# A change to a kernel

A Trainium2 kernel in raw Bass for eight cores. Each change is traced through the code before it is run; then its result is given, and at the end why.

## The inputs

From the reference program:

~~~python
D_MODEL = 1024
BATCH = 2
SEQ = 8192
DEPTH = 2
MIX_WIDTH = D_MODEL
HEAD_DIM = 64
ATTN_HEADS = 8
ATTN_KV_HEADS = 2
ATTN_REP = ATTN_HEADS // ATTN_KV_HEADS
ATTN_WIDTH = ATTN_HEADS * HEAD_DIM
KV_WIDTH = ATTN_KV_HEADS * HEAD_DIM
WINDOW = 128
BLOCK = 128
ATTN_SCALE = HEAD_DIM ** -0.5
GMLP_HEADS = 4
GMLP_WIDTH = GMLP_HEADS * HEAD_DIM
CHUNK = 128
POOL_GROUPS = 4
POOL_GROUP_DIM = 64
POOL_WIDTH = POOL_GROUPS * POOL_GROUP_DIM
POOL_WINDOWS = (2, 4, 8, 16)
IN_WIDTH = ATTN_WIDTH + 2 * KV_WIDTH + 2 * GMLP_WIDTH + POOL_WIDTH
D_FF = 2816
EPS = 1e-6
kernel_name = "hybrid_macaron_swa_gmlp_pool"
def setup_inputs(seed: int = 0) -> dict:
    key = jax.random.key(seed)
    ks = jax.random.split(key, 24)
    f32 = jnp.float32
    def nrm(k, shape, scale):
        return jax.random.normal(k, shape, f32) * scale
    def gain(k, shape):
        return 1.0 + 0.02 * jax.random.normal(k, shape, f32)
    return {
        "x": jax.random.normal(ks[0], (BATCH, SEQ, D_MODEL), f32),
        "ffn1_norm": gain(ks[1], (DEPTH, D_MODEL)),
        "ffn1_w_gate": nrm(ks[2], (DEPTH, D_MODEL, D_FF), D_MODEL ** -0.5),
        "ffn1_w_up": nrm(ks[3], (DEPTH, D_MODEL, D_FF), D_MODEL ** -0.5),
        "ffn1_w_down": nrm(ks[4], (DEPTH, D_FF, D_MODEL), D_FF ** -0.5),
        "mix_norm": gain(ks[5], (DEPTH, D_MODEL)),
        "w_in": nrm(ks[6], (DEPTH, D_MODEL, IN_WIDTH), D_MODEL ** -0.5),
        "attn_sinks": nrm(ks[7], (DEPTH, ATTN_HEADS), 0.5),
        "gmlp_v_norm": gain(ks[8], (DEPTH, GMLP_WIDTH)),
        "gmlp_w_s": nrm(ks[9], (DEPTH, GMLP_HEADS, CHUNK, CHUNK), CHUNK ** -0.5),
        "gmlp_b": gain(ks[10], (DEPTH, GMLP_HEADS, CHUNK)),
        "pool_w": nrm(ks[11], (DEPTH, POOL_GROUPS, POOL_GROUP_DIM, POOL_GROUP_DIM), POOL_GROUP_DIM ** -0.5),
        "pool_scale": gain(ks[12], (DEPTH, POOL_WIDTH)),
        "w_out": nrm(ks[13], (DEPTH, MIX_WIDTH, D_MODEL), MIX_WIDTH ** -0.5),
        "ffn2_norm": gain(ks[14], (DEPTH, D_MODEL)),
        "ffn2_w_gate": nrm(ks[15], (DEPTH, D_MODEL, D_FF), D_MODEL ** -0.5),
        "ffn2_w_up": nrm(ks[16], (DEPTH, D_MODEL, D_FF), D_MODEL ** -0.5),
        "ffn2_w_down": nrm(ks[17], (DEPTH, D_FF, D_MODEL), D_FF ** -0.5),
        "final_norm": gain(ks[18], (D_MODEL,)),
    }
~~~

## The kernel

This version passes the check below. Parts that the changes do not touch are left out, as marked.

~~~python
import contextlib
import numpy as np
import concourse.bass as bass
import concourse.mybir as mybir
from concourse.bass_utils import run_bass_kernel_spmd
F32 = mybir.dt.float32
BF16 = mybir.dt.bfloat16
AF = mybir.ActivationFunctionType
ALU = mybir.AluOpType
AX = mybir.AxisListType
ENGS = ("pe", "act", "dve", "pool", "sp")
D = 1024
DFF = 2816
NFC = DFF // 128
DEPTH = 2
SEQ = 8192
BATCH = 2
NCORES = 8
OWN = 2048
HALO = 256
T = OWN + HALO
NB = T // 128
OWNB = HALO // 128
SPLIT = 9
HT = 9 * 128
MXB = 3
MXT = MXB * 128
EPS = 1e-6
QUARTERS = [6, 6, 5, 5]
NCV = 78
HEAD_PERM = [0, 4, 1, 5, 2, 6, 3, 7]
MASKV = -1.0e30
NFRONT = 6
FILLS = 2
SKEW = 2
NWS = 4
NMS = 2
TABLE = {"silu": 18, "tanh": 0, "exp": 0, "gelu": 11, "sqrt": 3}
HAS_TANH = (0, 11, 18)
class Res:
    __slots__ = ("writer", "readers")
    def __init__(self):
        self.writer = None
        self.readers = []
class Handle:
    __slots__ = ("pool", "i", "res", "users", "left", "order")
    def __init__(self, pool):
        self.pool = pool
        self.i = None
        self.res = Res()
        self.users = []
        self.left = 0
class BufPool:
    def __init__(self, n, exclusive=False):
        self.n = n
        self.exclusive = exclusive
        self.cur = [None] * n
        self.sems = None
        self.queue = []
        self.turn = 0
    def new(self):
        return Handle(self)
class Task:
    __slots__ = ("id", "eng", "instrs", "deps", "dur", "cls", "sem", "opens", "handles", "func",
                 "start", "fin", "idx", "val", "nleft", "outs", "nbytes", "lag", "xpose")
class Prog:
    def __init__(self, nc):
        self.nc = nc
        self.tasks = []
        self.n_dma_sem = 0
        self.cls = 1
    def new_dma_sem(self):
        self.n_dma_sem += 1
        return self.n_dma_sem - 1
    def add(self, eng, instrs, dur, rd=(), wr=(), func=None, sem=None, nbytes=0, cls=None, lag=0.0, xpose=False, after=()):
        t = Task()
        t.id = len(self.tasks)
        t.eng, t.instrs, t.dur, t.func, t.sem, t.nbytes = eng, list(instrs), dur, func, sem, nbytes
        t.cls = self.cls if cls is None else cls
        t.lag = lag
        t.xpose = xpose
        t.opens, t.handles = [], []
        deps = set()
        def plain(x, write):
            if isinstance(x, Handle):
                if not x.users:
                    t.opens.append(x)
                    x.order = len(x.pool.queue)
                    x.pool.queue.append(x)
                if t not in x.users:
                    x.users.append(t)
                    t.handles.append(x)
                write = write or x.pool.exclusive
                x = x.res
            if write:
                if x.writer is not None:
                    deps.add(x.writer)
                deps.update(x.readers)
                x.writer = t
                x.readers = []
            else:
                if x.writer is not None:
                    deps.add(x.writer)
                x.readers.append(t)
        for x in rd:
            plain(x, False)
        for x in wr:
            plain(x, True)
        deps.update(after)
        deps.discard(t)
        t.deps = deps
        t.outs = []
        t.start = t.fin = None
        self.tasks.append(t)
        return t
    def schedule(self):
        for t in self.tasks:
            t.nleft = len(t.deps)
            for d in t.deps:
                d.outs.append(t)
# ... lines 121 to 159 left out
        while left:
            pick = None
            for e in ENGS:
                cand = None
                fe = free[e]
                for t in avail[e]:
# ... lines 166 to 169 left out
                    if e in ("pe", "sp"):
                        key = (s, t.cls, t.id)
                    else:
                        key = (s, r, t.id)
# ... lines 174 to 203 left out
            dur = t.dur
            if e == "act" and t.func is not None:
                ok = table in HAS_TANH if t.func == "tanh" else table == TABLE[t.func]
                if not ok:
                    dur += 1.35
                    table = TABLE[t.func]
            t.start = s
            free[e] = s + dur
# ... lines 212 to 235 left out
    def emit(self, finals):
# ... lines 237 to 265 left out
        with contextlib.ExitStack() as st:
            esem = {e: st.enter_context(nc.semaphore("s_" + e)) for e in ENGS if e != "sp"}
            dsem = [st.enter_context(nc.semaphore("d%d" % i)) for i in range(self.n_dma_sem)]
# ... lines 269 to 284 left out
            def _(e):
                run("pe", e)
            @block.scalar
            def _(e):
                run("act", e)
            @block.vector
            def _(e):
                run("dve", e)
            @block.gpsimd
            def _(e):
                run("pool", e)
            @block.sync
            def _(e):
                run("sp", e)
                for t in finals:
                    e.wait_ge(dsem[t.sem], t.val)
def split_tiles(b0, b1, mx=MXB):
    n = b1 - b0
    k = -(-n // mx)
    base, rem = divmod(n, k)
    out = []
    b = b0
    for i in range(k):
        s = base + (1 if i < rem else 0)
        out.append((b, b + s))
        b += s
    return out
def t_mm(*ns):
    return sum(max(n / 2400.0 + 0.0025, 0.056) for n in ns)
def t_act(n, ap=0):
    return 0.19 + 0.093 * ap + n / 1200.0
def t_dve(n):
    return 0.15 + n / 960.0
def t_pool(n):
    return 0.19 + n * 0.0017
def build_program():
    nc = bass.Bass("TRN2", target_bir_lowering=False)
    def din(name, shape):
        return nc.dram_tensor(name, list(shape), F32, kind="ExternalInput").ap()
# ... lines 324 to 335 left out
    out_d = nc.dram_tensor("out", [128, OWN // 128, 8, 128], F32, kind="ExternalOutput").ap()
    with contextlib.ExitStack() as st:
        def sb(name, shape, dt):
            return st.enter_context(nc.sbuf_tensor("s_" + name, list(shape), dt))
        X = sb("X", [128, NB, 8, 128], F32)
        H = sb("H", [128, 8, T], BF16)
        aT = sb("aT", [128, max(QUARTERS), HT], BF16)
        FW = sb("FW", [128, NWS, 2048], BF16)
        MW = sb("MW", [128, NMS, 2048], BF16)
        QT = sb("QT", [128, 4, HT], BF16)
        KP = sb("KP", [128, 2, HT + 128], BF16)
        VP = sb("VP", [128, 10, 2, 128], BF16)
        GUT = sb("GUT", [128, 2, HT], BF16)
        GVN = sb("GVN", [128, 9, 256], BF16)
        PTt = sb("PTt", [128, 1, 16 + MXT], F32)
        dT = sb("dT", [128, 1, MXT], BF16)
        carry = sb("carry", [128, 2, 16], F32)
        Eb = sb("Eb", [128, 2, 2, 256], F32)
        Pm = sb("Pm", [128, 2, 512], BF16)
        PTs = sb("PTs", [128, 8, 4, 128], BF16)
        tgb = sb("tgb", [128, 3, 256], F32)
        stm = sb("stm", [128, 2, MXT], F32)
        sqb = sb("sqb", [128, 2, 2, MXT], BF16)
        accb = sb("accb", [128, 2, MXT], F32)
        smb = sb("smb", [128, 4, 16], F32)
        gst = sb("gst", [128, 16], F32)
        t16 = sb("t16", [128, 16], F32)
        cvec = sb("cvec", [128, NCV], F32)
        nsink = sb("nsink", [128, 16], F32)
        poolc = sb("poolc", [128, 32], F32)
        vng = sb("vng", [128, 256], F32)
        WT = sb("WT", [128, 512], BF16)
        biasB = sb("biasB", [128, 256], F32)
        BD = sb("BD", [128, 256], BF16)
        masks = sb("masks", [128, 512], BF16)
        onesm = sb("onesm", [128, 128], BF16)
        epsc = sb("epsc", [128, 2], F32)
        PS = st.enter_context(nc.psum_tensor("PS", [128, 8, 512], F32))
        P = Prog(nc)
        pF = BufPool(4, exclusive=True)
        pG = BufPool(4, exclusive=True)
        pFW = BufPool(NWS)
        pFW.sems = [P.new_dma_sem() for _ in range(NWS)]
        pMW = BufPool(NMS)
        pMW.sems = [P.new_dma_sem() for _ in range(NMS)]
        pst = BufPool(2)
        psq = BufPool(2)
        pacc = BufPool(1)
        pE = BufPool(2)
        pPm = BufPool(2)
        pPm.sems = [P.new_dma_sem() for _ in range(2)]
        pPTs = BufPool(8)
        ptg = BufPool(3)
        psm = BufPool(4)
        def fb(h):
            return PS[:, h.i, :]
        def gb(h):
            return PS[:, 4 + h.i, :]
        rX = [[Res() for _ in range(8)] for _ in range(NB)]
        rH = [[Res() for _ in range(8)] for _ in range(NB)]
        rA = {}
        rQ, rGU, rKP, rVP, rGV = {}, {}, {}, {}, {}
        rPT = [Res()] * 2
        rdT = [Res()] * 2
        rcar, rgst, rt16 = Res(), Res(), Res()
        def rs(d, *keys):
            out = []
            for k in keys:
                if k not in d:
                    d[k] = Res()
                out.append(d[k])
            return out
        rc, rcb, rks, rcv, reps, rvng, rbias, rWT, rBD, rmk = [Res() for _ in range(10)]
        def I(name, *a, **kw):
            return lambda e: getattr(e, name)(*a, **kw)
        def mm(out, lhsT, rhs, start, stop):
            return lambda e: e.matmul(out(), lhsT=lhsT(), rhs=rhs(), start=start, stop=stop)
        def xs(a0, a1, k):
            return X[:, a0:a1, k, :]
        def tv(ap):
            return ap.rearrange("p (b t) -> p b t", t=128)
        tiles0 = split_tiles(0, SPLIT) + split_tiles(SPLIT, NB)
        loads = []
        xsem = [P.new_dma_sem() for _ in tiles0]
        def load_x(i, k0, k1, after=()):
            b0, b1 = tiles0[i]
            return P.add("sp", [I("dma_start", out=X[:, b0:b1, k0:k1, :], in_=xT_d[:, b0:b1, k0:k1, :])], 0.1,
                         wr=[rX[b][k] for b in range(b0, b1) for k in range(k0, k1)],
                         sem=xsem[i] if k0 == 0 else P.new_dma_sem(), nbytes=512 * (b1 - b0) * 128 * (k1 - k0) * 0.6, after=after)
        P.add("dve", [I("memset", epsc[:, 0:1], EPS)], 0.2, wr=[reps])
        P.add("sp", [I("dma_start", out=cvec[:], in_=cvec_d)], 0.1, wr=[rcv], sem=P.new_dma_sem(), nbytes=40000)
        x0 = [load_x(0, 0, 4), load_x(0, 4, 8)]
        xa = [load_x(i, 0, 8) for i in (1, 2)]
        P.add("dve", [I("memset", onesm[:], 1.0 / D)], 0.2, wr=[rks])
        P.add("act", [lambda e: e.activation(out=epsc[:, 1:2], in_=epsc[:, 0:1], func=AF.Sqrt)], 0.25, rd=[reps], wr=[Res()], func="sqrt", cls=0)
        gate = {1: x0, 2: xa[0:1], 3: xa[1:2]}
        def rest(w3):
            P.add("sp", [
                I("dma_start", out=poolc[:], in_=poolc_d),
            ], 0.1, rd=[rcv], wr=[rc], sem=P.new_dma_sem(), nbytes=20000, after=[w3])
            for i in range(3, len(tiles0)):
                load_x(i, 0, 8, after=[w3])
        def consts_layer(l):
            after = [t for t in P.tasks if t.sem == "ring"][7:8] if l == 0 else []
            P.add("sp", [I("dma_start", out=vng[:], in_=vng_d[:, l * 256:(l + 1) * 256])], 0.1, wr=[rvng], sem=P.new_dma_sem(), nbytes=131072, after=after)
            P.add("sp", [I("dma_start", out=biasB[:], in_=biasB_d[:, l * 256:(l + 1) * 256])], 0.1, wr=[rbias], sem=P.new_dma_sem(), nbytes=131072, after=after)
            P.add("pool", [I("dma_start", out=WT[:], in_=wsT_d[:, l * 512:(l + 1) * 512])], 1.0, wr=[rWT], sem=P.new_dma_sem(), nbytes=131072, after=after)
            P.add("pool", [I("dma_start", out=BD[:], in_=poolbd_d[:, l * 256:(l + 1) * 256])], 1.0, wr=[rBD], sem=P.new_dma_sem(), nbytes=65536, after=after)
            P.add("pool", [lambda e: e.affine_select(out=WT[:].rearrange("p (a i) -> p a i", i=128), in_=WT[:].rearrange("p (a i) -> p a i", i=128),
                                                     pattern=[[0, 4], [1, 128]], compare_op=ALU.is_ge, fill=0.0, base=0, channel_multiplier=-1)],
                  2.0, wr=[rWT])
            if l == 0:
                P.add("pool", [I("dma_start", out=masks[:], in_=masks_d)], 1.0, wr=[rmk], sem=P.new_dma_sem(), nbytes=131072, after=after)
                P.add("dve", [I("tensor_scalar", out=nsink[:], in0=cvec[:, 62:78], scalar1=-1.0, scalar2=None, op0=ALU.mult)],
                      0.2, rd=[rcv], wr=[rcb])
                P.add("dve", [I("memset", KP[64:128, 0, :], 0.0), I("memset", KP[0:64, 1, :], 0.0),
                              I("memset", VP[:, :, 0, 64:128], 0.0), I("memset", VP[:, :, 1, 0:64], 0.0)], 3.0, wr=[rcb])
        def cv(col, n=1):
            return cvec[:, col:col + n]
        def norm_tile(b0, b1, gcol, dst, dres, cls=0, direct=False):
            t0, t1 = b0 * 128, b1 * 128
            NT = t1 - t0
            def square(i):
                q = psq.new()
                P.add("act", [lambda e, : e.activation(out=sqb[:, q.i, :, 0:NT].rearrange("p k (b t) -> p b k t", t=128),
                                                                in_=X[:, b0:b1, 2 * i:2 * i + 2, :], func=AF.Square)],
                      t_act(2 * NT), rd=[rX[b][k] for b in range(b0, b1) for k in (2 * i, 2 * i + 1)], wr=[q], cls=cls)
                return q
            def lane(ap):
                return ap[:, :, 0:NT]
            if direct:
                h = pG.new()
                for i in range(4):
                    q = square(i)
                    P.add("pe", [mm(lambda: gb(h)[:, 0:NT], lambda: onesm[:], lambda q=q, j=j: sqb[:, q.i, j, 0:NT],
                                    i == 0 and j == 0, i == 3 and j == 1) for j in range(2)],
                          t_mm(NT, NT), rd=[q, rks], wr=[h], cls=cls)
            else:
                ac = pacc.new()
                q0 = square(0)
                q1 = square(1)
                P.add("pool", [lambda e: e.tensor_tensor(out=lane(accb), in0=lane(sqb[:, q0.i, :, :]), in1=lane(sqb[:, q1.i, :, :]), op=ALU.add)],
                      t_pool(2 * NT), rd=[q0, q1], wr=[ac], cls=cls)
                for i in (2, 3):
                    q = square(i)
                    P.add("pool", [lambda e, q=q: e.tensor_tensor(out=lane(accb), in0=lane(accb), in1=lane(sqb[:, q.i, :, :]), op=ALU.add)],
                          t_pool(2 * NT), rd=[q], wr=[ac], cls=cls)
                r = psq.new()
                P.add("pool", [lambda e: e.tensor_tensor(out=sqb[:, r.i, 0, 0:NT], in0=accb[:, 0, 0:NT], in1=accb[:, 1, 0:NT], op=ALU.add)],
                      t_pool(NT), rd=[ac], wr=[r], cls=cls)
                h = pG.new()
                P.add("pe", [mm(lambda: gb(h)[:, 0:NT], lambda: onesm[:], lambda: sqb[:, r.i, 0, 0:NT], True, True)],
                      t_mm(NT), rd=[r, rks], wr=[h], cls=cls)
            P.add("act", [lambda e: e.activation(out=gb(h)[:, 0:NT], in_=gb(h)[:, 0:NT], func=AF.Sqrt, bias=epsc[:, 0:1], scale=1.0)],
                  t_act(NT, 1), rd=[reps], wr=[h], func="sqrt", cls=cls)
            P.add("dve", [lambda e: e.reciprocal(out=gb(h)[:, 0:NT], in_=gb(h)[:, 0:NT])], 0.15 + NT / 160.0, wr=[h], cls=cls)
            for k in range(8):
                P.add("dve", [lambda e, k=k: e.scalar_tensor_tensor(out=dst(k), in0=xs(b0, b1, k), scalar=cv(gcol + k),
                                                                     in1=tv(gb(h)[:, 0:NT]), op0=ALU.mult, op1=ALU.mult)],
                      t_dve(NT), rd=[h, rcv] + [rX[b][k] for b in range(b0, b1)], wr=dres(k), cls=cls)
        def norm_half(b0, b1, gcol, direct=False):
            for (a0, a1) in split_tiles(b0, b1):
                norm_tile(a0, a1, gcol, lambda k, a0=a0, a1=a1: tv(H[:, k, a0 * 128:a1 * 128]),
                          lambda k, a0=a0, a1=a1: [rH[b][k] for b in range(a0, a1)], direct=direct)
        def ffn(fid, hb0, b0, b1, mode, tail=None):
            tl = split_tiles(b0, b1)
            def gate_up(w, j, a0, a1):
                t0, t1 = a0 * 128, a1 * 128
                NT = t1 - t0
                l0, l1 = t0 - hb0 * 128, t1 - hb0 * 128
                hres = [rH[b][k] for b in range(a0, a1) for k in range(8)]
                g, u = pF.new(), pF.new()
                def proj(ps, o):
                    P.add("pe", [mm(lambda: fb(ps)[:, 0:NT], lambda k=k: FW[:, w.i, o + k * 128:o + (k + 1) * 128],
                                    lambda k=k: H[:, k, t0:t1], k == 0, k == 7) for k in range(8)],
                          t_mm(*[NT] * 8), rd=[w] + hres, wr=[ps])
                proj(g, 0)
                proj(u, 1024)
                s = pst.new()
                ra = rs(rA, *[(j, b - hb0) for b in range(a0, a1)])
                if mode == "silu":
                    P.add("act", [lambda e: e.activation(out=stm[:, s.i, 0:NT], in_=fb(g)[:, 0:NT], func=AF.Silu)],
                          t_act(NT), rd=[g], wr=[s], func="silu")
                else:
                    P.add("act", [lambda e: e.activation(out=stm[:, s.i, 0:NT], in_=fb(g)[:, 0:NT], func=AF.Tanh, scale=0.5)],
                          t_act(NT), rd=[g], wr=[s], func="tanh")
                    P.add("dve", [lambda e: e.scalar_tensor_tensor(
                        out=stm[:, s.i, 0:NT], in0=stm[:, s.i, 0:NT], scalar=1.0, in1=fb(g)[:, 0:NT],
                        op0=ALU.add, op1=ALU.mult)], t_dve(NT), rd=[g], wr=[s])
                P.add("dve", [lambda e: e.tensor_tensor(
                    out=aT[:, j, l0:l1], in0=stm[:, s.i, 0:NT], in1=fb(u)[:, 0:NT], op=ALU.mult)],
                    t_dve(NT), rd=[s, u], wr=ra)
            def down(w, d, G, a0, a1):
                t0, t1 = a0 * 128, a1 * 128
                NT = t1 - t0
                l0, l1 = t0 - hb0 * 128, t1 - hb0 * 128
                o = pF.new()
                w0 = (d % 2) * G * 128
                P.add("pe", [mm(lambda: fb(o)[:, 0:NT], lambda j=j: FW[:, w.i, w0 + j * 128:w0 + (j + 1) * 128],
                                lambda j=j: aT[:, j, l0:l1], j == 0, j == G - 1) for j in range(G)],
                      t_mm(*[NT] * G), rd=[w] + rs(rA, *[(j, b - hb0) for j in range(G) for b in range(a0, a1)]), wr=[o])
                P.add("dve", [lambda e: e.scalar_tensor_tensor(
                    out=xs(a0, a1, d), in0=tv(fb(o)[:, 0:NT]), scalar=0.5 if mode == "silu" else 0.25,
                    in1=xs(a0, a1, d), op0=ALU.mult, op1=ALU.add)],
                    t_dve(NT), rd=[o], wr=[rX[b][d] for b in range(a0, a1)])
            def load_gu(c):
                w = pFW.new()
                first = fid == 0 and hb0 == 0
                t = P.add("pool", [lambda e: e.dma_start(out=FW[:, w.i, :], in_=wgu_d[fid, c])], 1.0,
                          wr=[w], sem="ring", nbytes=128 * 4096, lag=0.5, after=gate.get(c, ()) if first else ())
                if first and c == 3:
                    rest(t)
                return w
            def load_dn(d, c0, G):
                w = pFW.new()
                P.add("pool", [lambda e: e.dma_start(
                    out=FW[:, w.i, 0:2 * G * 128].rearrange("p (d n) -> p d n", d=2),
                    in_=wdn_d[fid, d:d + 2, :, c0 * 128:(c0 + G) * 128].rearrange("d p n -> p d n"))], 1.0,
                    wr=[w], sem="ring", nbytes=128 * G * 512, lag=0.5)
                return w
            c0 = 0
            for G in QUARTERS:
                for j in range(G):
                    w = load_gu(c0 + j)
                    for (a0, a1) in tl:
                        gate_up(w, j, a0, a1)
                if tail and c0 + G == NFC:
                    ws = [load_dn(d, c0, G) for d in range(0, 8, 2)]
                    for (a0, a1) in tail:
                        for d in range(8):
                            down(ws[d // 2], d, G, a0, a1)
                        final([(a0, a1)], True)
                    return
                for d in range(8):
                    if d % 2 == 0:
                        w = load_dn(d, c0, G)
                    for (a0, a1) in tl:
                        down(w, d, G, a0, a1)
                c0 += G
        def mixer(l, zb0, zb1, ob0, base, first):
            P.cls = 0
            tl = split_tiles(zb0, zb1)
            def hr(a0, a1):
                return [rH[b][k] for b in range(a0, a1) for k in range(8)]
            def yr(b, m0, m1):
                return [rH[b][k] for k in range(m0, m1)]
            def load(src):
                w = pMW.new()
                t0 = [t for t in P.tasks if t.sem == "ring"][3:4]
                P.add("pool", [lambda e: e.dma_start(out=MW[:, w.i, :], in_=src)], 1.0,
                      wr=[w], sem="ring", nbytes=128 * 4096, lag=0.3, after=t0)
                return w
            def zmm(w, o, a0, x0, a1):
                g = pG.new()
                N = a1 * 128 - x0
                P.add("pe", [mm(lambda: gb(g)[:, 0:N], lambda k=k: MW[:, w.i, o + k * 128:o + (k + 1) * 128],
                                lambda k=k: H[:, k, x0:a1 * 128], k == 0, k == 7) for k in range(8)],
                      t_mm(*[N] * 8), rd=[w] + hr(a0, a1), wr=[g])
                return g, N
            def k_tile(w, a0, a1):
                g, N = zmm(w, 0, a0, a0 * 128, a1)
                x0, x1 = (a0 - base) * 128, (a1 - base) * 128
                P.add("act", [lambda e, hh=hh: e.activation(out=KP[hh * 64:(hh + 1) * 64, hh, x0:x1],
                                                            in_=gb(g)[hh * 64:(hh + 1) * 64, 0:N], func=AF.Copy) for hh in range(2)],
                      2 * t_act(N), rd=[g, rcb], wr=rs(rKP, *range(a0 - base, a1 - base)))
            def v_block(w, b):
                g = pG.new()
                P.add("pe", [mm(lambda: gb(g)[:, 0:128], lambda k=k: H[:, k, b * 128:(b + 1) * 128],
                                lambda k=k: MW[:, w.i, 1024 + k * 128:1024 + (k + 1) * 128], k == 0, k == 7) for k in range(8)],
                      t_mm(*[128] * 8), rd=[w] + hr(b, b + 1), wr=[g])
                P.add("dve", [lambda e, hh=hh: e.tensor_copy(out=VP[:, b - base, hh, hh * 64:(hh + 1) * 64],
                                                             in_=gb(g)[:, hh * 64:(hh + 1) * 64]) for hh in range(2)],
                      2 * t_dve(64), rd=[g, rcb], wr=rs(rVP, b - base))
            def q_tile(w, o, c, a0, a1):
                g, N = zmm(w, o, a0, a0 * 128, a1)
                x0, x1 = (a0 - ob0) * 128, (a1 - ob0) * 128
                P.add("act", [lambda e: e.activation(out=QT[:, c, x0:x1], in_=gb(g)[:, 0:N], func=AF.Copy, scale=0.125)],
                      t_act(N), rd=[g, rcb], wr=rs(rQ, *[(c, b - base) for b in range(a0, a1)]))
            def u_tile(w, i, a0, a1):
                g, N = zmm(w, i * 1024, a0, a0 * 128, a1)
                x0, x1 = (a0 - ob0) * 128, (a1 - ob0) * 128
                P.add("act", [lambda e: e.activation(out=GUT[:, i, x0:x1], in_=gb(g)[:, 0:N], func=AF.Gelu_apprx_tanh)],
                      t_act(N), rd=[g], wr=rs(rGU, *[(i, b - base) for b in range(a0, a1)]), func="gelu")
            def gv_tile(w, a0, a1):
                nb = a1 - a0
                gls = [ptg.new() for _ in range(nb)]
                def one(i, b, gl):
                    g = pG.new()
                    P.add("pe", [mm(lambda: gb(g)[:, 0:256], lambda k=k: H[:, k, b * 128:(b + 1) * 128],
                                    lambda k=k: MW[:, w.i, k * 256:(k + 1) * 256], k == 0, k == 7) for k in range(8)],
                          t_mm(*[256] * 8), rd=[w] + hr(b, b + 1), wr=[g])
                    P.add("act", [lambda e: e.activation(out=tgb[:, gl.i, :], in_=gb(g)[:, 0:256], func=AF.Gelu_apprx_tanh)],
                          t_act(256), rd=[g], wr=[gl], func="gelu")
                    P.add("act", [lambda e: e.activation(out=gb(g)[:, 256:512], in_=tgb[:, gl.i, :], func=AF.Square,
                                                         accum_out=gst[:, i:i + 1])],
                          t_act(256) + 0.1, rd=[gl], wr=[rgst, g])
                def nrm(i, b, gl):
                    P.add("dve", [lambda e: e.scalar_tensor_tensor(
                        out=GVN[:, b - ob0, :], in0=tgb[:, gl.i, :], scalar=gst[:, 8 + i:9 + i], in1=vng[:],
                        op0=ALU.mult, op1=ALU.mult)], t_dve(256) * 1.2, rd=[rgst, gl, rvng], wr=rs(rGV, b - ob0))
                for i in range(nb):
                    one(i, a0 + i, gls[i])
                P.add("act", [lambda e: e.activation(out=gst[:, 4:4 + nb], in_=gst[:, 0:nb], func=AF.Sqrt, bias=epsc[:, 0:1], scale=1.0 / 256)],
                      t_act(3, 1), rd=[reps], wr=[rgst], func="sqrt")
                P.add("dve", [lambda e: e.reciprocal(out=gst[:, 8:8 + nb], in_=gst[:, 4:4 + nb])], 0.18, wr=[rgst])
                for i in range(nb):
                    nrm(i, a0 + i, gls[i])
            def pool_tile(z, c, a0, a1):
                o0 = max(a0, ob0)
                t0 = a0 * 128
                NT = (a1 - a0) * 128
                x0 = max(o0 * 128 - 32, t0)
                off = x0 - t0
                U = 16 + NT
                ulo = 16 + (o0 - a0) * 128
                no = NT - (o0 - a0) * 128
                tp = t_pool(no + 12)
                g, N = z
                if a0 > zb0 or not first:
                    P.add("pool", [lambda e: e.tensor_copy(out=PTt[:, 0, 0:16], in_=carry[:, c, :])], 0.25, rd=[rcar], wr=[rPT[c]])
                P.add("act", [lambda e: e.activation(out=PTt[:, 0, 16 + off:16 + off + N], in_=gb(g)[:, 0:N], func=AF.Copy)],
                      t_act(N), rd=[g], wr=[rPT[c]])
                P.add("pool", [lambda e: e.tensor_copy(out=carry[:, c, :], in_=PTt[:, 0, NT:NT + 16])], 0.25, rd=[rPT[c]], wr=[rcar])
                SA, SB = pE.new(), pE.new()
                def ev(h):
                    return Eb[:, h.i, :, :].rearrange("p i k -> p (i k)")
                lo = ulo - 14
                P.add("pool", [lambda e: e.tensor_tensor(out=ev(SA)[:, lo:U], in0=PTt[:, 0, lo:U], in1=PTt[:, 0, lo - 1:U - 1], op=ALU.add)],
                      tp, rd=[rPT[c]], wr=[SA, SB])
                def padd(o, i, lo, sh):
                    P.add("pool", [lambda e: e.tensor_tensor(out=ev(o)[:, lo:U], in0=ev(i)[:, lo:U], in1=ev(i)[:, lo - sh:U - sh], op=ALU.add)],
                          tp, rd=[i], wr=[o])
                padd(SB, SA, ulo - 12, 2)
                if c == 1:
                    padd(SA, SB, ulo - 8, 4)
                    padd(SB, SA, ulo, 8)
                def diff(p0, p1, S):
                    P.add("dve", [lambda e: e.scalar_tensor_tensor(
                        out=dT[p0:p1, 0, ulo - 16:NT], in0=ev(S)[p0:p1, ulo:U],
                        scalar=cvec[p0:p1, 60 + c:61 + c], in1=PTt[p0:p1, 0, ulo:U], op0=ALU.mult, op1=ALU.subtract)],
                          t_dve(no) * 1.3, rd=[S, rPT[c], rc], wr=[rdT[c]])
                    if o0 <= OWNB < a1:
                        u0 = 16 + (OWNB - a0) * 128
                        P.add("dve", [lambda e: e.tensor_tensor(
                            out=t16[p0:p1, :], in0=ev(S)[p0:p1, u0:u0 + 16],
                            in1=poolc[p0:p1, c * 16:(c + 1) * 16], op=ALU.mult)], 0.2, rd=[S, rc], wr=[rt16])
                        P.add("dve", [lambda e: e.tensor_tensor(out=dT[p0:p1, 0, u0 - 16:u0], in0=t16[p0:p1, :],
                                                                in1=PTt[p0:p1, 0, u0:u0 + 16], op=ALU.subtract)], 0.2, rd=[rt16, rPT[c]], wr=[rdT[c]])
                diff(0, 64, SA)
                diff(64, 128, SB)
                P.add("pe", [mm(lambda: gb(g)[:, 0:no], lambda: BD[:, c * 128:(c + 1) * 128],
                                lambda: dT[:, 0, ulo - 16:NT], True, True)], t_mm(no), rd=[rdT[c], rBD], wr=[g])
                P.add("act", [lambda e: e.activation(out=H[:, 6 + c, o0 * 128:a1 * 128], in_=gb(g)[:, 0:no],
                                                     func=AF.Copy, scale=cv(56 + l * 2 + c))],
                      t_act(no, 1), rd=[g, rc], wr=[r for b in range(o0, a1) for r in yr(b, 6 + c, 7 + c)])
            def unit(b, ty, gi, pt):
                mk = masks[:, 256:512] if b == OWNB else masks[:, 0:256]
                q0, q1 = (b - ob0) * 128, (b - ob0 + 1) * 128
                k0, k1 = (b - base - 1) * 128, (b - base + 1) * 128
                s, E, pm, sm = pG.new(), pE.new(), pPm.new(), psm.new()
                def S3():
                    return gb(s).rearrange("p (i k) -> p i k", i=2)
                def sv(a, n=2):
                    return smb[:, sm.i, a:a + n]
                sc = l * 8 + gi * 4 + ty * 2
                P.add("pe", [mm(lambda i=i: gb(s)[:, i * 256:(i + 1) * 256], lambda i=i: QT[:, 2 * gi + i, q0:q1],
                                lambda: KP[:, ty, k0:k1], True, True) for i in range(2)],
                      t_mm(256, 256), rd=rs(rQ, (2 * gi, b - base), (2 * gi + 1, b - base)) + rs(rKP, b - base - 1, b - base), wr=[s])
                P.add("dve", [lambda e: e.tensor_tensor(out=S3(), in0=S3(), in1=mk.unsqueeze(1).broadcast_to([128, 2, 256]), op=ALU.add)],
                      t_dve(512), rd=[rmk], wr=[s])
                P.add("dve", [lambda e: e.tensor_reduce(out=sv(0), in_=S3(), axis=AX.X, op=ALU.max, negate=True)],
                      t_dve(512), rd=[s], wr=[sm])
                P.add("dve", [lambda e: e.tensor_tensor(out=sv(2), in0=sv(0), in1=nsink[:, sc:sc + 2], op=ALU.min)],
                      0.1, rd=[rcb], wr=[sm])
                P.add("dve", [lambda e: e.tensor_tensor(out=sv(4), in0=sv(2), in1=nsink[:, sc:sc + 2], op=ALU.subtract)],
                      0.1, rd=[rcb], wr=[sm])
                P.add("act", [lambda e, i=i: e.activation(out=Eb[:, E.i, i, :], in_=gb(s)[:, i * 256:(i + 1) * 256], func=AF.Exp,
                                                          bias=sv(2 + i, 1), scale=1.0, accum_out=sv(6 + i, 1)) for i in range(2)]
                      + [lambda e: e.activation(out=sv(8), in_=sv(4), func=AF.Exp)],
                      2 * (t_act(256, 1) + 0.1) + 0.25, rd=[s], wr=[E, sm], func="exp")
                P.add("dve", [lambda e: e.tensor_tensor(out=sv(10), in0=sv(6), in1=sv(8), op=ALU.add)], 0.1, wr=[sm])
                P.add("dve", [lambda e: e.reciprocal(out=sv(12), in_=sv(10))], 0.18, wr=[sm])
                P.add("pool", [lambda e: e.tensor_tensor(out=Pm[:, pm.i, :].rearrange("p (k i j) -> p i k j", k=2, i=2),
                                                         in0=Eb[:, E.i, :, :].rearrange("p i (k j) -> p i k j", k=2),
                                                         in1=sv(12).unsqueeze(2).unsqueeze(3).broadcast_to([128, 2, 2, 128]), op=ALU.mult)],
                      t_pool(512), rd=[E, sm], wr=[pm])
                P.add("sp", [lambda e: e.dma_start_transpose(out=PTs[:, pt.i, :, :], in_=Pm[:, pm.i, :])], 1.2,
                      rd=[pm], wr=[pt], sem=pm, xpose=True)
            def pv(b, gi, pts, o):
                P.add("pe", [mm(lambda: gb(o)[:, gi * 256:(gi + 1) * 256], lambda ty=ty, kb=kb: VP[:, b - base - 1 + kb, ty, :],
                                lambda ty=ty, kb=kb: PTs[:, pts[ty].i, 2 * kb:2 * kb + 2, :].rearrange("p i q -> p (i q)"),
                                ty == 0 and kb == 0, ty == 1 and kb == 1) for ty in range(2) for kb in range(2)],
                      t_mm(*[256] * 4), rd=pts + rs(rVP, b - base - 1, b - base), wr=[o], lag=3.0)
                if gi == 1:
                    P.add("act", [lambda e: e.activation(out=H[:, 0:4, b * 128:(b + 1) * 128],
                                                         in_=gb(o).rearrange("p (c q) -> p c q", c=4), func=AF.Copy)],
                          t_act(512), rd=[o], wr=yr(b, 0, 4))
                    gmlp(b)
            def gmlp(b):
                q0, q1 = (b - ob0) * 128, (b - ob0 + 1) * 128
                g, tg = pG.new(), ptg.new()
                P.add("pe", [mm(lambda h=h: gb(g)[:, h * 128:(h + 1) * 128], lambda h=h: GVN[:, b - ob0, (h // 2) * 128:(h // 2 + 1) * 128],
                                lambda h=h: WT[:, h * 128:(h + 1) * 128], True, True) for h in range(4)],
                      t_mm(*[128] * 4), rd=rs(rGV, b - ob0) + [rWT], wr=[g])
                def bias(hh):
                    P.add("dve", [lambda e: e.tensor_tensor(
                        out=tgb[hh * 64:(hh + 1) * 64, tg.i, :].rearrange("p (c q) -> p c q", c=2),
                        in0=gb(g)[hh * 64:(hh + 1) * 64, :].rearrange("p (c h q) -> p c h q", c=2, h=2)[:, :, hh, :],
                        in1=biasB[hh * 64:(hh + 1) * 64, :].rearrange("p (c q) -> p c q", c=2), op=ALU.add)],
                          t_dve(256), rd=[g, rbias], wr=[tg])
                bias(0)
                bias(1)
                P.add("pool", [lambda e: e.tensor_tensor(out=H[:, 4:6, b * 128:(b + 1) * 128], in0=tgb[:, tg.i, :].rearrange("p (c q) -> p c q", c=2),
                                                         in1=GUT[:, 0:2, q0:q1], op=ALU.mult)],
                      t_pool(256), rd=[tg] + rs(rGU, (0, b - base), (1, b - base)), wr=yr(b, 4, 6))
            def wout(w, d, a0, a1):
                t0, t1 = a0 * 128, a1 * 128
                NT = t1 - t0
                g = pG.new()
                w0 = (d % 2) * 1024
                P.add("pe", [mm(lambda: gb(g)[:, 0:NT], lambda m=m: MW[:, w.i, w0 + m * 128:w0 + (m + 1) * 128],
                                lambda m=m: H[:, m, t0:t1], m == 0, m == 7) for m in range(8)],
                      t_mm(*[NT] * 8), rd=[w] + hr(a0, a1), wr=[g])
                P.add("dve", [lambda e: e.tensor_tensor(out=xs(a0, a1, d), in0=tv(gb(g)[:, 0:NT]), in1=xs(a0, a1, d), op=ALU.add)],
                      t_dve(NT), rd=[g], wr=[rX[b][d] for b in range(a0, a1)])
            norm_half(zb0, zb1, l * 24 + 8)
# ... lines 762 to 817 left out
            for d in range(8):
                if d % 2 == 0:
                    w = load(wout_d[l, d // 2])
                for (a0, a1) in split_tiles(ob0, zb1):
                    wout(w, d, a0, a1)
            P.cls = 1
        finals = []
        def final(tl, direct=False):
            for (a0, a1) in tl:
                t0, t1 = a0 * 128, a1 * 128
                norm_tile(a0, a1, 48, lambda k, a0=a0, a1=a1: xs(a0, a1, k), lambda k, a0=a0, a1=a1: [rX[b][k] for b in range(a0, a1)], cls=0, direct=direct)
                for k in range(0, 8, 4):
                    finals.append(P.add("sp", [I("dma_start", out=out_d[:, a0 - OWNB:a1 - OWNB, k:k + 4, :], in_=X[:, a0:a1, k:k + 4, :])], 0.1,
                                        rd=[rX[b][j] for b in range(a0, a1) for j in range(k, k + 4)], sem=P.new_dma_sem(),
                                        nbytes=2048 * (t1 - t0)))
        for l in range(DEPTH):
            norm_half(l, SPLIT, l * 24, direct=l == 0)
            ffn(2 * l, 0, l, SPLIT, "silu")
            consts_layer(l)
            norm_half(SPLIT, NB, l * 24)
            ffn(2 * l, SPLIT, SPLIT, NB, "tanh")
            mixer(l, l, SPLIT, l + 1, l, True)
            norm_half(l + 1, SPLIT, l * 24 + 16)
            ffn(2 * l + 1, 0, l + 1, SPLIT, "tanh")
            mixer(l, SPLIT, NB, SPLIT, SPLIT - 1, False)
            norm_half(SPLIT, NB, l * 24 + 16)
            if l == DEPTH - 1:
                final(split_tiles(OWNB, SPLIT))
            ffn(2 * l + 1, SPLIT, SPLIT, NB, "silu", [(9, 12), (12, 15), (15, 17), (17, 18)] if l == DEPTH - 1 else None)
        P.schedule()
        P.emit(finals)
# ... lines 849 to 851 left out
def _prep_shared(inp):
    f = np.float32
    sh = {}
    def stack(a, b):
        return np.stack([inp[a][0], inp[b][0], inp[a][1], inp[b][1]]).astype(f)
# ... lines 857 to 865 left out
    def piece(l, cols):
        n = len(cols)
        return w_in[l][:, cols].reshape(8, 128, n).transpose(1, 0, 2).reshape(128, 8 * n)
# ... lines 869 to 901 left out
    sh["wsT"] = np.ascontiguousarray(ws.transpose(3, 0, 1, 2).reshape(128, DEPTH * 4 * 128))
    gb = np.asarray(inp["gmlp_b"], dtype=f)
    bB = np.zeros((128, DEPTH, 2, 128), dtype=f)
    for l in range(DEPTH):
        for h in range(4):
            pr, hh = h // 2, h % 2
            bB[hh * 64:(hh + 1) * 64, l, pr, :] = gb[l, h][None, :]
    sh["biasB"] = bB.reshape(128, DEPTH * 256)
    pw = np.asarray(inp["pool_w"], dtype=f)
# ... lines 911 to 946 left out
_NC_CACHE = {}
# ... lines 948 to 966 left out
~~~

## The check

Each version is built for the chip and then run in the instruction-level simulator with its race detector on. The run must end, and the outputs must be finite and agree with the reference within bounds. A version can fail by a data race, a semaphore race, a deadlock, NaN or inf, wrong values, a read of memory that it has not written, or a refusal by the build. The simulator fills memory that was never written with NaN and refuses most reads of bytes that still belong to an earlier tile.

## Change 1, to the kernel above

~~~diff
--- before.py
+++ after.py
@@ -35,7 +35,7 @@
 SKEW = 2
 NWS = 4
 NMS = 2
-TABLE = {"silu": 18, "tanh": 0, "exp": 0, "gelu": 11, "sqrt": 3}
+TABLE = {"silu": 18, "tanh": 0, "exp": 0, "gelu": 11, "ln": 6}
 HAS_TANH = (0, 11, 18)
 class Res:
     __slots__ = ("writer", "readers")
@@ -427,7 +427,7 @@
         x0 = [load_x(0, 0, 4), load_x(0, 4, 8)]
         xa = [load_x(i, 0, 8) for i in (1, 2)]
         P.add("dve", [I("memset", onesm[:], 1.0 / D)], 0.2, wr=[rks])
-        P.add("act", [lambda e: e.activation(out=epsc[:, 1:2], in_=epsc[:, 0:1], func=AF.Sqrt)], 0.25, rd=[reps], wr=[Res()], func="sqrt", cls=0)
+        P.add("act", [lambda e: e.activation(out=epsc[:, 1:2], in_=epsc[:, 0:1], func=AF.Ln)], 0.25, rd=[reps], wr=[Res()], func="ln", cls=0)
         gate = {1: x0, 2: xa[0:1], 3: xa[1:2]}
         def rest(w3):
             P.add("sp", [
@@ -486,9 +486,9 @@
                 h = pG.new()
                 P.add("pe", [mm(lambda: gb(h)[:, 0:NT], lambda: onesm[:], lambda: sqb[:, r.i, 0, 0:NT], True, True)],
                       t_mm(NT), rd=[r, rks], wr=[h], cls=cls)
-            P.add("act", [lambda e: e.activation(out=gb(h)[:, 0:NT], in_=gb(h)[:, 0:NT], func=AF.Sqrt, bias=epsc[:, 0:1], scale=1.0)],
-                  t_act(NT, 1), rd=[reps], wr=[h], func="sqrt", cls=cls)
-            P.add("dve", [lambda e: e.reciprocal(out=gb(h)[:, 0:NT], in_=gb(h)[:, 0:NT])], 0.15 + NT / 160.0, wr=[h], cls=cls)
+            P.add("act", [lambda e: e.activation(out=gb(h)[:, 0:NT], in_=gb(h)[:, 0:NT], func=AF.Ln, bias=epsc[:, 0:1], scale=1.0),
+                          lambda e: e.activation(out=gb(h)[:, 0:NT], in_=gb(h)[:, 0:NT], func=AF.Exp, scale=-0.5)],
+                  2 * t_act(NT, 1), rd=[reps], wr=[h], func="ln", cls=cls)
             for k in range(8):
                 P.add("dve", [lambda e, k=k: e.scalar_tensor_tensor(out=dst(k), in0=xs(b0, b1, k), scalar=cv(gcol + k),
                                                                      in1=tv(gb(h)[:, 0:NT]), op0=ALU.mult, op1=ALU.mult)],
@@ -635,9 +635,9 @@
                         op0=ALU.mult, op1=ALU.mult)], t_dve(256) * 1.2, rd=[rgst, gl, rvng], wr=rs(rGV, b - ob0))
                 for i in range(nb):
                     one(i, a0 + i, gls[i])
-                P.add("act", [lambda e: e.activation(out=gst[:, 4:4 + nb], in_=gst[:, 0:nb], func=AF.Sqrt, bias=epsc[:, 0:1], scale=1.0 / 256)],
-                      t_act(3, 1), rd=[reps], wr=[rgst], func="sqrt")
-                P.add("dve", [lambda e: e.reciprocal(out=gst[:, 8:8 + nb], in_=gst[:, 4:4 + nb])], 0.18, wr=[rgst])
+                P.add("act", [lambda e: e.activation(out=gst[:, 4:4 + nb], in_=gst[:, 0:nb], func=AF.Ln, bias=epsc[:, 0:1], scale=1.0 / 256),
+                              lambda e: e.activation(out=gst[:, 8:8 + nb], in_=gst[:, 4:4 + nb], func=AF.Exp, scale=-0.5)],
+                      2 * t_act(3, 1), rd=[reps], wr=[rgst], func="ln")
                 for i in range(nb):
                     nrm(i, a0 + i, gls[i])
             def pool_tile(z, c, a0, a1):
~~~

### Trace

1. The diff, hunk by hunk.
 - `TABLE` loses `"sqrt": 3` and gains `"ln": 6`. It holds scheduling keys only.
 - The warm-up activation on `epsc[:, 1:2]` changes from Sqrt to Ln, with `func="ln"`.
 - `norm_tile`: the ACT Sqrt task and the DVE reciprocal task on `gb(h)[:, 0:NT]` become one ACT task of two instructions, Ln then Exp with scale -0.5. Both work in place in the `pG` bank.
 - `gv_tile`: the ACT Sqrt task (`gst[:, 0:nb]` to columns 4..) and the DVE reciprocal task (columns 4.. to 8..) become one ACT task: Ln into `gst[:, 4:4+nb]`, then Exp into `gst[:, 8:8+nb]`.

2. Are the scheduler's keys complete? The printed pick code reads `table == TABLE[t.func]`. The functions the printed tasks name after the change are silu, tanh, gelu, exp and ln, and all are keys. No printed task still passes `func="sqrt"`. `schedule` is partly left out, and an unseen mention of `"sqrt"` cannot be judged. In the printed part, 6 is not in `HAS_TANH`, so the simulated table state counts a switch of 1.35 after an ln task. The value affects only `dur`, and so the order chosen, not correctness.

3. Warm-up. `epsc[:, 0:1]` is written by `memset(..., EPS)` with `wr=[reps]`, and the activation has `rd=[reps]`, so the dependency stands. Ln(1e-6) is about -13.8, which is finite. It goes to `epsc[:, 1:2]`, and no printed line reads that column. Nothing fails here.

4. Is the arithmetic right? The old chain gives 1/sqrt(m + eps). The new one gives exp(-0.5·ln(m + eps)), the same value. m is a mean of squares, so m + 1e-6 is positive and Ln is finite. For `gst`, scale 1/256 turns the sum of 256 squares into a mean, as before. The Exp has scale -0.5 and no bias, and its result near m = 1 is about 1. The Trainium skill's page on ScalarE's activation tables gives exp a generation budget of 400 ULP, about 5e-5 relative at most, which is small beside the bf16 operands. Wrong values or NaN do not come from the formula itself.

5. Operand legality. ACT may read and write PSUM with fp32 elements, and `PS` is F32. NT is at most 384, inside a bank of 512. `gst` is [128, 16] F32. With nb up to 3, columns 0..2 hold the sums, 4..6 the logs and 8..10 the results, so none overlap.

6. How does a consumer get the result? In `norm_tile` the DVE `scalar_tensor_tensor` tasks have `rd=[h, ...]`. `h` comes from `pG`, which is exclusive, so each depends on the last toucher of `h`. That is now the ACT task, where it used to be the DVE reciprocal. This is a cross-engine dependency of the kind the program already expresses everywhere. `nrm` has `rd=[rgst, gl, rvng]`, and its writer is now the ACT task. Both edges exist at task level. Could the DVE see the Ln value instead of the Exp value? That depends on which instruction carries the increment, and `run` is left out. The multi-instruction PE tasks need the last instruction's completion, so the same treatment covers the pair's end.

7. Inside the pair: what orders the Exp behind the Ln? Take the first direct tile, l = 0, blocks 0..2, NT = 384, bank 4 + h.i. Instruction 0 reads `PS[:, 4+h.i, 0:384]` and writes the same bytes. Instruction 1 reads those 384 columns and overwrites them. That is a read after write, and a write after write, on one engine. `P.add` computes dependencies only between tasks: `x.writer = t` is set once per resource, and `deps.discard(t)` removes any self-edge. So no edge exists between instructions of one list, and the task carries a single `t.idx` for others to wait on.

8. Does ScalarE's order of issue close that? Its queue is strict FIFO, which orders starts. The Trainium skill's page on VectorE (DVE perf modes) states that a same-engine read-after-write is not safe without a semaphore. It measured a ScalarE accumulator output, used as the next operation's `scale`, read stale. The ScalarE page says back-to-back ACTIVATEs overlap by about 93 ns. So the Exp may start while the Ln's last columns are still on their way to the bank, and program order alone does not order the accesses.

9. Do other lists of several instructions already rely on such an order? The printed lists are:
 - `k_tile`: two Copies into disjoint partition halves.
 - `v_block`: two copies into disjoint columns.
 - The memset list: `KP` and `VP` regions, disjoint.
 - `unit`: two Exps into `Eb[:, E.i, i, :]` with sums to `sv(6 + i, 1)`, then an Exp from `sv(4)` to `sv(8)`. Columns 6, 7 and 8..9 are disjoint, and the third reads 4..5, written by an earlier DVE task.
 - The matmul lists: PE accumulation, or writes to separate columns, in a bank, where PSUM writes land in issue order.

 None has an instruction that reads what an earlier one in the list wrote. Dependent steps are split into separate tasks even on one engine: `sv(10)` then `sv(12)`, and `t16` then the subtract into `dT`. That gives each step a task value to be waited on. The new pairs are the first to break this shape. Whether `run` could add a wait between instructions of a list is not shown. The printed `Task` has only one `val` and no per-instruction dependency data, so nothing printed supplies one.

10. The second site, the `gst` pair, has the same fault. With nb = 3, Ln writes columns 4..6 and Exp reads 4..6 straight after. The operands are 3 elements long, so the read follows closest here and the stale case is most exposed. The first trip would read never-written or old columns; a later trip would read the previous tile's logs.

11. Removed waits. The old Sqrt-to-reciprocal step crossed from ACT to DVE with a task dependency, and so had a wait. Both reciprocals are gone and their waits with them. The scheduler draws up its order from the same graph, so removing a node creates no cycle. Deadlock does not follow. No DMA semaphore is touched.

12. Weighing. The values, spaces, operands and task edges hold. The two Ln/Exp pairs have a same-engine dependency with no semaphore between, on every schedule, and the first `norm_tile` meets it at the start of the run. A race detector that asks for ordering by semaphore should report the Exp's access of the PSUM bank against the Ln's write. The remaining doubt is the unseen `run` and the unseen part of `schedule`. The forecast is a data race.

Verdict before the run: it fails with a data race (chance of passing: 8 in 100).

### Result

The version failed with a data race.

~~~text
RaceCondition: Single-core race (core 0)
READ(PS) without proper synchronization with prior op WRITE(PS) which is Activation instruction #6, but this READ is only synchronized with Activation instructions through #5.
Prior Instruction I-18608 : ACT Activation out=[dt.float32@PS_set+2048:[[4096, 128], [1, 384]]] in=[dt.float32@PS_set+2048:[[4096, 128], [1, 384]], dt.float32@s_epsc_set:[[2, 128], [1, 1]], 1, 0] func=ActivationFunctionType.Ln 
Current Instruction I-18609 : ACT Activation out=[dt.float32@PS_set+2048:[[4096, 128], [1, 384]]] in=[dt.float32@PS_set+2048:[[4096, 128], [1, 384]], 0, -0.5, 0] func=ActivationFunctionType.Exp  update:S[s_act]++1
~~~

## Trying a fix

Step 7 found this fault. The message's READ by I-18609, the Exp, on 384 columns of `PS` follows Activation instruction #6, the Ln I-18608, while synchronized only through #5. Step 10's `gst` pair has the same slip. Each Exp needs its own task, ordered through `h` or `rgst`.

~~~diff
--- before.py
+++ after.py
@@ -487,7 +487,8 @@
                 P.add("pe", [mm(lambda: gb(h)[:, 0:NT], lambda: onesm[:], lambda: sqb[:, r.i, 0, 0:NT], True, True)],
                       t_mm(NT), rd=[r, rks], wr=[h], cls=cls)
-            P.add("act", [lambda e: e.activation(out=gb(h)[:, 0:NT], in_=gb(h)[:, 0:NT], func=AF.Ln, bias=epsc[:, 0:1], scale=1.0),
-                          lambda e: e.activation(out=gb(h)[:, 0:NT], in_=gb(h)[:, 0:NT], func=AF.Exp, scale=-0.5)],
-                  2 * t_act(NT, 1), rd=[reps], wr=[h], func="ln", cls=cls)
+            P.add("act", [lambda e: e.activation(out=gb(h)[:, 0:NT], in_=gb(h)[:, 0:NT], func=AF.Ln, bias=epsc[:, 0:1], scale=1.0)],
+                  t_act(NT, 1), rd=[reps], wr=[h], func="ln", cls=cls)
+            P.add("act", [lambda e: e.activation(out=gb(h)[:, 0:NT], in_=gb(h)[:, 0:NT], func=AF.Exp, scale=-0.5)],
+                  t_act(NT), wr=[h], func="ln", cls=cls)
             for k in range(8):
                 P.add("dve", [lambda e, k=k: e.scalar_tensor_tensor(out=dst(k), in0=xs(b0, b1, k), scalar=cv(gcol + k),
@@ -636,7 +637,8 @@
                 for i in range(nb):
                     one(i, a0 + i, gls[i])
-                P.add("act", [lambda e: e.activation(out=gst[:, 4:4 + nb], in_=gst[:, 0:nb], func=AF.Ln, bias=epsc[:, 0:1], scale=1.0 / 256),
-                              lambda e: e.activation(out=gst[:, 8:8 + nb], in_=gst[:, 4:4 + nb], func=AF.Exp, scale=-0.5)],
-                      2 * t_act(3, 1), rd=[reps], wr=[rgst], func="ln")
+                P.add("act", [lambda e: e.activation(out=gst[:, 4:4 + nb], in_=gst[:, 0:nb], func=AF.Ln, bias=epsc[:, 0:1], scale=1.0 / 256)],
+                      t_act(3, 1), rd=[reps], wr=[rgst], func="ln")
+                P.add("act", [lambda e: e.activation(out=gst[:, 8:8 + nb], in_=gst[:, 4:4 + nb], func=AF.Exp, scale=-0.5)],
+                      t_act(3), wr=[rgst], func="ln")
                 for i in range(nb):
                     nrm(i, a0 + i, gls[i])
~~~

Each Exp task now depends on its Ln task through `h` or `rgst`. The printed `gv_tile` already needs such a wait on ACT, from the Square's accumulated sums to the former Sqrt, so `run` likely supplies it. The two task counts equal those before the change, and no buffer grows. The remaining risks are a different schedule in the left-out lines and the error of the Ln and Exp approximations, both small beside the evidence for the repair. Chance of passing: 91 in 100.

The patched version passed the check.

The pass confirms that an Exp in a task of its own is ordered behind its Ln. The patch cures the fault and gives up only the one-task form of each pair. Both hunks were tried together, so the `gst` hunk is not proven alone, and the patched version was not run on a chip. The forecast's "`run` likely supplies it" was a guess at left-out lines. No other printed list needs the mend.

## Why change 1 failed

The deciding rule is that a same-engine read after write with no explicit drain between needs a semaphore wait. It comes from the Trainium skill's VectorE page. Before the change, the Sqrt and the reciprocal were separate tasks on ACT and DVE, so a task dependency lay between them.

Harm on a chip is likely. The same page measured stale reads between consecutive dependent operations, and the ScalarE page gives an overlap of back-to-back ACTIVATEs. This exact PSUM pair was not run on a chip.

The trace in hindsight. The forecast of the trace was right. Step 7 decided it, with step 9 showing that no printed list of the passing kernel has such a pair.

One detail is false and one is too broad. Step 6 says of the `norm_tile` consumers "each depends on the last toucher of `h`. That is now the ACT task": `pG` is exclusive, so this holds for k = 0 only, and the other seven depend on the preceding DVE task. Step 2 says the table state "counts a switch of 1.35 after an ln task": this holds when a silu, tanh, gelu or exp task follows, but a following ln task, or one with `func` None, adds nothing.

Steps 6 and 9 left the behaviour of `run` open. The message settles it for this list: only the last instruction increments, and no wait is put between. The second fault, the `gst` pair of step 10, was not reported, and the patched version does not have it.

To carry over. When a change merges steps into one instruction list whose dependencies and semaphore value are kept per task, check whether any instruction reads what an earlier one in that list writes, even on the same in-order engine.
